# A change to a kernel

A Trainium2 kernel in raw Bass. Each change is traced through the code before it is run; then its result is given, and at the end why.

## The inputs

From the reference program:

~~~python
D_MODEL = 2048
BATCH = 1
SEQ = 256
DEPTH = 1
BRANCH_W = D_MODEL // 2
N_BRANCH = 3
RW_HEAD = 64
RW_HEADS = BRANCH_W // RW_HEAD
RW_DECAY_RANK = 64
RW_AAA_RANK = 64
RW_LN_EPS = 64e-5
RW_COLS = 4 * BRANCH_W + RW_DECAY_RANK + RW_AAA_RANK
SSD_HEAD = 64
SSD_HEADS = BRANCH_W // SSD_HEAD
SSD_GROUPS = 4
SSD_STATE = 128
SSD_CONV = 4
SSD_CHUNK = 128
SSD_XBC = BRANCH_W + 2 * SSD_GROUPS * SSD_STATE
SSD_COLS = BRANCH_W + SSD_XBC + SSD_HEADS
SSD_NORM_EPS = 1e-5
SC_CONV = 3
SC_COLS = 4 * BRANCH_W
GATE_COLS = N_BRANCH * D_MODEL
IN_COLS = RW_COLS + SSD_COLS + SC_COLS + GATE_COLS
NORM_EPS = 1e-6
kernel_name = "hybrid_rwkv7_mamba2_shortconv_gated_merge"
_drawn_inputs = setup_inputs
def setup_inputs(seed: int = 0) -> dict:
    key = jax.random.key(seed)
    ks = jax.random.split(key, 24)
    f32 = jnp.float32
    nrm = lambda k, shape, s: jax.random.normal(k, shape, f32) * s
    dt0 = jnp.exp(jax.random.uniform(ks[14], (DEPTH, SSD_HEADS), f32) * (np.log(0.1) - np.log(0.001)) + np.log(0.001))
    return {
        'x': nrm(ks[0], (BATCH, SEQ, D_MODEL), 1.0),
        'norm_w': 1.0 + nrm(ks[1], (DEPTH, D_MODEL), 0.05),
        'w_in': nrm(ks[2], (DEPTH, D_MODEL, IN_COLS), D_MODEL ** -0.5),
        'rw_mu': jax.random.uniform(ks[3], (DEPTH, RW_COLS), f32),
        'rw_w0': jax.random.uniform(ks[4], (DEPTH, BRANCH_W), f32, -6.0, 1.0),
        'rw_w2': nrm(ks[5], (DEPTH, RW_DECAY_RANK, BRANCH_W), 0.5 * RW_DECAY_RANK ** -0.5),
        'rw_a0': nrm(ks[6], (DEPTH, BRANCH_W), 0.5),
        'rw_a2': nrm(ks[7], (DEPTH, RW_AAA_RANK, BRANCH_W), 0.5 * RW_AAA_RANK ** -0.5),
        'rw_kk': 0.85 + nrm(ks[8], (DEPTH, BRANCH_W), 0.05),
        'rw_ka': 1.0 + nrm(ks[9], (DEPTH, BRANCH_W), 0.05),
        'rw_rk': nrm(ks[10], (DEPTH, RW_HEADS, RW_HEAD), 0.1),
        'rw_ln_w': 1.0 + nrm(ks[11], (DEPTH, BRANCH_W), 0.05),
        'rw_ln_b': nrm(ks[12], (DEPTH, BRANCH_W), 0.01),
        'ssd_conv_w': nrm(ks[13], (DEPTH, SSD_CONV, SSD_XBC), SSD_CONV ** -0.5),
        'ssd_conv_b': nrm(ks[15], (DEPTH, SSD_XBC), 0.01),
        'ssd_dt_bias': dt0 + jnp.log(-jnp.expm1(-dt0)),
        'ssd_a_log': jnp.log(jax.random.uniform(ks[16], (DEPTH, SSD_HEADS), f32, 1.0, 16.0)),
        'ssd_d': 1.0 + nrm(ks[17], (DEPTH, SSD_HEADS), 0.1),
        'ssd_norm_w': 1.0 + nrm(ks[18], (DEPTH, BRANCH_W), 0.05),
        'sc_conv_w': nrm(ks[19], (DEPTH, SC_CONV, BRANCH_W), SC_CONV ** -0.5),
        'w_branch': nrm(ks[20], (DEPTH, N_BRANCH, BRANCH_W, D_MODEL), BRANCH_W ** -0.5),
        'w_out': nrm(ks[21], (DEPTH, D_MODEL, D_MODEL), D_MODEL ** -0.5),
        'final_norm_w': 1.0 + nrm(ks[22], (D_MODEL,), 0.05),
    }
def setup_inputs(seed=0):
    import zlib
    import numpy as np
    out = dict(_drawn_inputs(seed))
    spreads = {}
    factors = {'rw_w2': 8.0,
     'rw_kk': 28.144,
     'rw_ka': 4.437,
     'rw_ln_w': 5.436,
     'rw_ln_b': 41.175,
     'ssd_conv_b': 8.0,
     'ssd_d': 2.846,
     'ssd_norm_w': 3.939}
    for name, (base, spread) in spreads.items():
        noise = np.random.default_rng([zlib.crc32(name.encode()), seed]).standard_normal(out[name].shape)
        drawn = base * np.exp(spread * noise) if base else spread * noise
        out[name] = __import__('jax').numpy.asarray(drawn.astype(out[name].dtype))
    for name, factor in factors.items():
        out[name] = (out[name] * factor).astype(out[name].dtype)
    return out
~~~

## The kernel

This version passes the check below. Parts that the changes do not touch are left out, as marked.

~~~python
from contextlib import ExitStack
import numpy as np
import concourse.bass as bass
from concourse import mybir
F32 = mybir.dt.float32
F32R = mybir.dt.float32r
ALU = mybir.AluOpType
ACT = mybir.ActivationFunctionType
AX = mybir.AxisListType
P = 128
D = 2048
T = 256
W = 1024
KT = D // P
CT = W // P
# ... lines 16 to 29 left out
CL = 64
NC = T // CL
CPB = P // CL
# ... lines 33 to 38 left out
ITER = 20
LAST = 12
# ... lines 41 to 47 left out
LAST_TILES = 6
MAIN_TILES = PRE_TILES + 7 * ITER_TILES + LAST_TILES
SLOTS = 2 * ITER
# ... lines 51 to 59 stand in the diff
    ctx = ExitStack()
    with ctx:
        def sb(name, shape, dt=F32):
            return ctx.enter_context(nc.sbuf_tensor(name, shape, dt))
# ... lines 64 to 72 left out
        ohi = sb("ohi", [P, CT, T], F32R)
        olo = sb("olo", [P, CT, T], F32R)
# ... lines 75 to 78 left out
        kdbd = work[:, 0:1024].rearrange("p (b w c n) -> p b w c n", b=2, w=2, c=CPB)
        uw = work[:, 1024:1536].rearrange("p (q n) -> p q n", q=4)
        yy = work[:, 1536:2048]
        s4 = work[:, 2048:4096].rearrange("p (q n) -> p q n", q=4)
        bc = work[:, 0:2048].rearrange("p (j t) -> p j t", j=8)
        lots = sb("lots", [P, 44, T])
        def lot(a, n=1):
            return lots[:, a, :] if n == 1 else lots[:, a:a + n, :]
        def flat(a, n):
            return lots[:, a:a + n, :].rearrange("p a t -> p (a t)")
        sh = lot(0, 4)
        gg = lot(4, 2)
# ... lines 91 to 97 left out
        ksq, nrm, rin, bon = (lot(n) for n in range(13, 17))
        lshift = lot(15)
        prow = lot(16).rearrange("p (a c) -> p a c", a=2)
        kr = flat(17, 2).rearrange("p (b w t) -> p b w t", b=2, w=2)
        tanhs = lot(19, 2)
        xs2, xst = lot(19), lot(20).rearrange("p (b n) -> p b n", b=2)
        sga, ls, lp = lot(21, 2), lot(23), lot(24)
        seg = flat(21, 3).rearrange("p (e n) -> p e n", e=2)
        vt = lot(25).rearrange("p (b n) -> p b n", b=2)
        xx = flat(26, 2)
        xx4 = xx.rearrange("p (b a n) -> p b a n", b=2, a=4)
# ... lines 109 to 115 stand in the diff
        knrm, krin = lot(11), lot(10)
        cv, cvt = lot(40), lot(41)
        yo, s2g = lot(30), lot(31)
# ... lines 119 to 125 left out
        scb = lot(35, 4)
        scc, scy, scf = lot(39), lot(40), lot(41)
        zp = lot(42, 2)
        sqs = lot(0, 8)
# ... lines 130 to 135 left out
        dskh = sb("dskh", [P, CT])
        ident = sb("ident", [P, P])
        mask4 = sb("mask4", [P, 4, P])
        m16s = sb("m16s", [P, P])
        m16b = lot(13)[:, 0:P]
# ... lines 141 to 146 stand in the diff
        lorat = sb("lorat", [P, 2, P])
        lr = sb("lr", [P, T])
        rowst = sb("rowst", [P, 24])
# ... lines 150 to 155 left out
        st = sb("st", [P, 2, NC, 64])
# ... lines 157 to 164 left out
        ps = ctx.enter_context(nc.psum_tensor("ps", [P, 8, 512], F32))
        A, B, C, E = (ps[:, n, :] for n in range(4, 8))
# ... lines 167 to 181 left out
        names = """f_sum z_ok kdbd_z const_z const_b const_m const_o prm_t prm_ok prm_d x_sq x_rt x_rs x_n x_tr h_hi h_lo ranks_sh lr_ok
            bc_s bc_th bc_ok sc_mm scm_ok dt_v dt_e dt_l dt_ae acs_ok
            dt_tr dat_ok shifted lora_mm tanh_wa sig_wa cum cum_prev exps kk_ok kk_sq kk_mm kk_max kk_rt kk_rin
# ... lines 185 to 191 stand in the diff
        block = ctx.enter_context(nc.Block())
        @block.sync
        def _(sp):
# ... lines 195 to 211 left out
            def load_lora(j):
                sp.dma_start(lorat[0:64, 0, :], rw_w2[0, :, bass.ds(j * P, P)]).then_inc(lora_in, 16)
                sp.dma_start(lorat[64:128, 1, :], rw_a2[0, :, bass.ds(j * P, P)]).then_inc(lora_in, 16)
# ... lines 215 to 283 left out
        def _(pool):
# ... lines 285 to 327 left out
                gp.tensor_tensor(scx[:, 2:2 + T], scb[:, 1, :], scb[:, 2, :], ALU.mult).then_inc(s["sc_cx"], 1)
                pool.wait_ge(s["yc_ok"], j + 1)
                gp.tensor_tensor(ysq, yc, yc, ALU.mult).then_inc(s["ysq_ok"], 1)
# ... lines 331 to 342 left out
            for j in range(CT):
                last = gp.tensor_tensor(sqs[:, j, :], o[:, 1, j, :], o[:, 1, j, :], ALU.mult)
            last.then_inc(s["sq_ok"], 1)
        @block.scalar
        def _(act):
# ... lines 348 to 392 left out
            def half_logits(j):
                act.wait_ge(s["lora_mm"], j + 1)
                sc.activation(tanhs[:, 0, :], A[:, 0:T], ACT.Tanh, scale=0.5, bias=halfb[:, bass.ds(j, 1)])
                sc.activation(tanhs[:, 1, :], C[:, 0:T], ACT.Tanh, scale=0.5,
                              bias=halfb[:, bass.ds(j + CT, 1)]).then_inc(s["tanh_wa"], 1)
            for c in range(PRE):
# ... lines 399 to 407 left out
                if c == 26:
                    act.wait_ge(s["dt_tr"], 1)
                    sc.activation(dat[:].rearrange("p w b h -> p (w b h)"), E[:, 0:64], ACT.Copy).then_inc(s["dat_ok"], 1)
                if c == 4:
                    act.wait_ge(s["const_m"], 1)
                    proj(0, 0, 2, pq[:, 0, 1:1 + T])
                    sc.activation(qq[:, 0, :], ps[:, 2, 0:T], ACT.Copy, scale=omm[:, 32:33]).then_inc(tile_out, 1)
# ... lines 415 to 417 left out
                if c % 4 == 0 and 8 <= c <= 20:
                    for t in range(2):
# ... lines 420 to 424 left out
                        sc.activation(cvt, cv, ACT.Tanh, scale=0.5).then_inc(s["bc_th"], 1)
                if c == 24:
                    act.wait_ge(s["ranks_sh"], 1)
                    sc.activation(lr[0:64, :], lshift[0:64, :], ACT.Tanh)
                    sc.activation(lr[64:128, :], lshift[64:128, :], ACT.Copy).then_inc(s["lr_ok"], 1)
# ... lines 430 to 451 left out
            def main(j, last):
                base = PRE + j * ITER
                strip0 = PRE_STRIPS + j * 5
                nchunks = LAST if last else ITER
                def split(c):
                    split_hi(base + c, c % RING, PRE // RING + j * (ITER // RING) + c // RING + 1)
                for t in range(2 * (LAST + GATES) if last else SLOTS):
# ... lines 459 to 473 left out
                    if t == 21:
                        act.wait_ge(s["shifted"], j * 4 + 4)
                        sc.activation(s2g, sh[:, 3, :], ACT.Tanh, scale=0.5).then_inc(s["g_th"], 1)
                    if t == 4:
# ... lines 478 to 480 left out
                        sc.activation(xx4[:, :, 0:4:3, :], cvk[:, :, 1, :].rearrange("p b (e n) -> p b e n", e=2),
                                      ACT.Copy).then_inc(s["vt_ok"], 1)
# ... lines 483 to 488 left out
                        op.then_inc(s["kdbd_ok"], 1)
                    if t == 8:
                        proj(strip0, 0, BANKS[0], xp[:, 3:3 + T]).then_inc(tile_out, 1)
                        proj(strip0, 1, BANKS[0] + 1, zp[:, 0, :])
                        sc.activation(zp[:, 1, :], ps[:, BANKS[0] + 1, 0:T], ACT.Tanh, scale=0.5).then_inc(tile_out, 1)
                    if t == 10:
                        act.wait_ge(s["acb_in"], j * 16 + 16)
                        for e in range(2):
                            for b in range(2):
                                op = sc.activation(seg[:, e, b * T:(b * T + T) if b == 0 else 384],
                                                   acb[:, e, b * P:T], ACT.Relu, scale=-1.0,
                                                   bias=dat[:, 0, b, bass.ds(2 * j + e, 1)])
# ... lines 501 to 510 stand in the diff
                                      scale=0.5).then_inc(s["xst_ok"], 1)
                    if t == 16:
                        proj(strip0 + 1, 0, BANKS[1], scb[:, 0, :]).then_inc(tile_out, 1)
                        proj(strip0 + 1, 1, BANKS[1] + 1, scb[:, 1, :]).then_inc(tile_out, 1)
                    if t == 15:
                        act.wait_ge(s["sol_tr"], j + 1)
                        for q in range(2, 4):
                            act.dma_start(tb[:, q, :, :], sol_2[8 * q:8 * q + 8, :, :, :]).then_inc(s["t_in"], 16)
# ... lines 519 to 524 stand in the diff
                    if t == V_P1 + 4:
                        act.wait_ge(s["yx_mm"], j + 1)
# ... lines 527 to 549 stand in the diff
                        shift_tile(j + 1, 0, t - 31, BANKS[3], strip0 + 3)
                    if t == 35 and not last:
                        kk_root(j + 1)
# ... lines 553 to 556 left out
            def split_merged(i):
                act.wait_ge(s["mt"], i + 1)
                src = ps[:, 4 + 2 * (i % 2):6 + 2 * (i % 2), :].rearrange("p a (k t) -> p (a k) t", k=2)
                sc.activation(hhi[:, 4 * i:4 * i + 4, :], src, ACT.Copy).then_inc(s["m_hi"], 1)
            for n in range(3):
                if n > 0:
                    base = MAIN_END + n * 4 * GATES
                    act.wait_ge(s["gn_ok"] if n == 1 else s["oa_ok"], CT)
                    act.wait_ge(chunk_used, base)
                    for half in range(2):
                        r = slice(4 * half, 4 * half + 4)
                        sc.activation(ohi[:, r, :], o[:, 2 - n, r, :], ACT.Copy).then_inc(s["osp_hi"], 1)
# ... lines 569 to 588 left out
            def outs(i, tail):
# ... lines 590 to 593 left out
                for b in range(2):
                    act.wait_ge(s["out_ok"], i * 2 + (b + 1))
                    sc.activation(sqd[:, b, :], xtok[:, b, bass.ds(i * OW, OW)], ACT.Square,
                                  accum_out=rowst[:, bass.ds(i + (8 + 4 * b), 1)]).then_inc(s["f_sq"], 1)
# ... lines 598 to 605 left out
            sc.activation(z[:, 1, 1024:D], z[:, 1, 1024:D], ACT.Copy, scale=rowst[:, 5:6]).then_inc(s["f_act"], 1)
# ... lines 607 to 609 left out
        def _(dve):
            v = nc.vector
            tt, ts, stt = v.tensor_tensor, v.tensor_scalar, v.scalar_tensor_tensor
            dve.wait_ge(s["const_m"], 1)
            for e in range(2):
                i = slice(64 - 64 * e, 128 - 64 * e)
# ... lines 616 to 621 stand in the diff
            v.reciprocal(rowst[:, 4:6], rowst[:, 2:4]).then_inc(s["x_rs"], 1)
            dve.wait_ge(s["x_rs"], 1)
            for b in range(2):
                ts(rdiag[:, b, :], ident[:], rowst[:, 4 + b:5 + b], None, ALU.mult).then_inc(s["x_n"], 1)
            dve.wait_ge(s["prm_ok"], 1)
            ts(omm[:], prm[:, MU:MU + 33], -1.0, 1.0, ALU.mult, ALU.add)
            ts(halfb[:], prm[:, W0:W0 + 16], 0.5, None, ALU.mult)
            def split_lo(c, slot, width=CW):
                dve.wait_ge(hi_done, c + 1)
                tt(wlo[:, slot, :, 0:width], raw[:, slot, :, 0:width], whi[:, slot, :, 0:width].bitcast(F32),
                   ALU.subtract).then_inc(lo_done, 1)
# ... lines 633 to 643 left out
            for k in range(KT):
                dve.wait_ge(s["h_hi"], k + 1)
                stt(hlo[:, k, :], ps[:, 4 + k % 4, 0:T], prm[:, NW + k:NW + k + 1], hhi[:, k, :].bitcast(F32),
                    ALU.mult, ALU.subtract).then_inc(s["h_lo"], 1)
# ... lines 648 to 650 left out
            ts(dskh[:], dsk[:], 0.5, None, ALU.mult).then_inc(s["prm_d"], 1)
            def shift(j, w):
                dve.wait_ge(tile_out, PRE_TILES + j * ITER_TILES - 3 + ORDER[w])
                stt(sh[:, w, :], pq[:, w, 0:T], prm[:, bass.ds(j + (MU + w * CT), 1)], qq[:, w, :], ALU.mult, ALU.add
                    ).then_inc(s["shifted"], 1)
            def shift_k(j):
                shift(j, 1)
                dve.wait_ge(s["shifted"], j * 4 + 1)
                ts(kk, sh[:, 1, :], prm[:, bass.ds(j + KK, 1)], None, ALU.mult).then_inc(s["kk_ok"], 1)
            def kk_floor(j):
                dve.wait_ge(s["kk_mm"], j + 1)
                ts(ksq, B[:, 0:T], 1e-24, None, ALU.max).then_inc(s["kk_max"], 1)
# ... lines 663 to 665 left out
            def decays(j):
                dve.wait_ge(s["tanh_wa"], j + 1)
                ts(sga, tanhs, 0.5, 0.5, ALU.mult, ALU.add).then_inc(s["sig_wa"], 1)
                dve.wait_ge(s["sig_wa"], j + 1)
                v.tensor_tensor_scan(ls, restart[:], sga[:, 0, :], 0.0, ALU.mult, ALU.add).then_inc(s["cum"], 1)
            for c in range(PRE):
# ... lines 672 to 681 left out
                if c == 4:
# ... lines 683 to 686 left out
                    stt(dts[:, 1, :], dts[:, 0, :], -1.0, dts[:, 0, :], ALU.mult, ALU.max).then_inc(s["dt_v"], 1)
                if c % 4 == 0 and 8 <= c <= 20:
                    for t in range(2):
# ... lines 690 to 693 left out
                        stt(bc[:, m, :], cvt, 1.0, cv, ALU.add, ALU.mult).then_inc(s["bc_ok"], 1)
                        dve.wait_ge(s["bc_ok"], m + 1)
                if c == 24:
                    dve.wait_ge(s["dt_e"], 1)
                    ts(dts[:, 3, :], dts[:, 2, :], 1.0, None, ALU.add).then_inc(s["dt_v"], 1)
                    dve.wait_ge(s["dt_v"], 2)
                    stt(dts[:, 1, :], dts[:, 3, :], -1.0, dts[:, 2, :], ALU.add, ALU.subtract).then_inc(s["dt_v"], 1)
# ... lines 701 to 703 left out
                    tt(dts[:, 2, :], dts[:, 1, :], dts[:, 5, :], ALU.mult).then_inc(s["dt_v"], 1)
                    dve.wait_ge(s["dt_v"], 5)
                    dve.wait_ge(s["dt_l"], 1)
                    tt(dts[:, 1, :], dts[:, 4, :], dts[:, 2, :], ALU.subtract).then_inc(s["dt_v"], 1)
                    dve.wait_ge(s["dt_v"], 6)
                    stt(dts[:, 5, :], dts[:, 0, :], 0.0, dts[:, 1, :], ALU.max, ALU.add).then_inc(s["dt_v"], 1)
                    dve.wait_ge(s["dt_v"], 7)
                    dve.wait_ge(s["dt_ae"], 1)
                    ts(dts[:, 3, :], dts[:, 5, :], dtc[:, 2:3], -1.0, ALU.mult, ALU.mult).then_inc(s["dt_v"], 1)
                    dve.wait_ge(s["dt_v"], 8)
                    v.tensor_tensor_scan(acs[:], ones[0:16, 0:1].broadcast_to([16, T]), dts[:, 3, :], 0.0,
                                         ALU.mult, ALU.add).then_inc(s["acs_ok"], 1)
                    for g in range(NG):
                        dve.wait_ge(s["sc_mm"], g + 1)
                        tt(scm[:, g, :], ps[:, 4 + g, 0:384], causal[:], ALU.mult).then_inc(s["scm_ok"], 1)
# ... lines 719 to 721 left out
            def gated(n, i):
                for b in range(2):
# ... lines 724 to 730 left out
                    if n == 0:
                        tt(m, sgt[:, b, :], ps[:, b, :], ALU.mult).then_inc(s["gy_ok"], 1)
                    else:
                        tt(gy[:, b, :], sgt[:, b, :], ps[:, b, :], ALU.mult).then_inc(s["gy_ok"], 1)
                        dve.wait_ge(s["gy_ok"], g + 1)
                        tt(m, m, gy[:, b, :], ALU.add).then_inc(s["mg_ok"], 1)
            def main(j, last):
                base = PRE + j * ITER
                nt = PRE_TILES + j * ITER_TILES
                nchunks = LAST if last else ITER
                def col(at):
                    return prm[:, bass.ds(j + at, 1)]
                def scores(b):
# ... lines 744 to 748 left out
                    tt(adt[:], ps[:, 4:6, 256:384], m16s[:].unsqueeze(1).broadcast_to([P, 2, P]), ALU.mult
                       ).then_inc(s["adt_ok"], 1)
# ... lines 751 to 753 left out
                    dve.wait_ge(s["adt_ok"], j * 2 + b + 1)
# ... lines 755 to 760 left out
                def solve_step(k):
# ... lines 762 to 767 left out
                    tt(prod, n.unsqueeze(2).broadcast_to([32, 2, k, k]), x, ALU.mult).then_inc(s["sol_p"], 1)
                    dve.wait_ge(s["sol_p"], j * 9 + k)
                    v.tensor_reduce(sol_t8[:, :, 33 * r + 1:33 * r + 1 + k], prod, AX.X, ALU.add).then_inc(s["sol_r"], 1)
                def solve_corner(k):
# ... lines 772 to 776 left out
                    tt(prod, left.unsqueeze(2).broadcast_to([32, 8, 8, 8]),
                       right.rearrange("p i t -> p t i").unsqueeze(1).broadcast_to([32, 8, 8, 8]), ALU.mult
                       ).then_inc(s["sol_p"], 1)
                    dve.wait_ge(s["sol_p"], j * 9 + k)
                    v.tensor_reduce(dst, prod, AX.X, ALU.add).then_inc(s["sol_r"], 1)
                def seg_times(e, b):
                    r = slice(0, T) if b == 0 else slice(T, 384)
                    return stt(seg[:, e, r].unsqueeze(1), seg[:, e, r].unsqueeze(1),
# ... lines 785 to 791 stand in the diff
                    if t == 0:
                        dve.wait_ge(s["kh_ok"], j + 1)
                        ts(k2, sga[:, 1, :], -1.0, col(KA), ALU.add, ALU.mult).then_inc(s["ka_t"], 1)
                        dve.wait_ge(s["ka_t"], j + 1)
                        stt(k2, k2, 1.0, sh[:, 1, :], ALU.add, ALU.mult).then_inc(s["k2_ok"], 1)
                    if t == 1:
                        dve.wait_ge(s["exps"], j + 1)
                        dve.wait_ge(s["k2_ok"], j + 1)
                        tt(kr[:, :, 1, :], sh[:, 0, :].rearrange("p (b t) -> p b t", b=2),
                           gg[:, 0, :].rearrange("p (b t) -> p b t", b=2), ALU.mult)
                        tt(kd, k2, gg[:, 1, :], ALU.mult)
# ... lines 803 to 806 left out
                        stt(bd, bv, -1.0, gg[:, 1, :], ALU.mult, ALU.mult).then_inc(s["prod_ok"], 1)
# ... lines 808 to 811 left out
                    if t == 22:
                        dve.wait_ge(s["shifted"], j * 4 + 4)
                        dve.wait_ge(s["g_th"], j + 1)
                        stt(s2g, s2g, 1.0, sh[:, 3, :], ALU.add, ALU.mult)
# ... lines 816 to 819 left out
                    if t == 17:
                        dve.wait_ge(s["t_in"], j * 64 + 64)
                        tt(tx.rearrange("p q w (h u) -> p (q w) h u", h=2),
                           tb[:].rearrange("p q w u -> p (q w) u").unsqueeze(2).broadcast_to([P, 8, 2, BLK]),
                           par[:].unsqueeze(1).broadcast_to([P, 8, 2, BLK]), ALU.mult).then_inc(s["tx_ok"], 1)
# ... lines 825 to 850 stand in the diff
                    if t == 9:
                        dve.wait_ge(s["n_in"], j * 64 + 64)
                        for k in range(1, 5):
# ... lines 854 to 872 left out
                    if t == 22:
                        dve.wait_ge(s["x_th"], j + 1)
                        stt(xs2, cvt, 1.0, cv, ALU.add, ALU.mult).then_inc(s["xs_ok"], 1)
                    if t == V_P1 + 1:
                        dve.wait_ge(s["rk_mm"], j + 1)
                        tt(bon, E[:, T:2 * T], sh[:, 2, :], ALU.mult).then_inc(s["bon_ok"], 1)
# ... lines 879 to 896 stand in the diff
                                dve.wait_ge(s["sc_s"], j * 3 + k)
                                op = stt(scy, scx[:, k:k + T], col(SCW + k * CT), scy, ALU.mult, ALU.add)
# ... lines 899 to 923 stand in the diff
                        ts(yo, yo, col(LNW), col(LNB), ALU.mult, ALU.add).then_inc(s["ln_v"], 1)
                        dve.wait_ge(s["ln_v"], j * 4 + 3)
                        tt(yo, yo, bon, ALU.add).then_inc(s["ln_v"], 1)
# ... lines 927 to 932 stand in the diff
            with dve.Fori(0, CT - 1) as j:
                main(j, False)
            main(CT - 1, True)
            gated(0, 0)
            def split_merged(i):
                r = slice(4 * i, 4 * i + 4)
                dve.wait_ge(s["m_hi"], i + 1)
                src = ps[:, 4 + 2 * (i % 2):6 + 2 * (i % 2), :].rearrange("p a (k t) -> p (a k) t", k=2)
                tt(hlo[:, r, :], src, hhi[:, r, :].bitcast(F32), ALU.subtract).then_inc(s["m_lo"], 1)
# ... lines 942 to 972 left out
            def outs(i, tail):
# ... lines 974 to 978 left out
                for b in range(2):
# ... lines 980 to 983 left out
                    tt(xtok[:, b, cols], ps[:, OUT_BANK[i] + b, :], xtok[:, b, cols], ALU.add).then_inc(s["out_ok"], 1)
                for b in range(2):
                    dve.wait_ge(s["out_ok"], i * 2 + (b + 1))
                    tt(z[:, b, cols], xtok[:, b, cols], fnw[:, cols], ALU.mult).then_inc(s["z_ok"], 1)
# ... lines 988 to 996 left out
            for b, half in ((0, 0), (0, 1), (1, 0)):
                part = z[:, b, half * 1024:(half + 1) * 1024]
                ts(part, part, rowst[:, 4 + b:5 + b], None, ALU.mult).then_inc(s["f_ok"], 1)
        @block.tensor
        def _(pe):
            mm, tr = nc.tensor.matmul, nc.tensor.transpose
# ... lines 1003 to 1005 left out
            tr(A[:, P:P + ROWS1], prow[0:ROWS1, 1, :], ident[0:ROWS1, 0:ROWS1]).then_inc(s["prm_t"], 1)
# ... lines 1007 to 1032 left out
            def norm_and_logits(j):
                pe.wait_ge(s["kk_sq"], j + 1)
                mm(B[:, 0:T], head1[:], ksq, start=True, stop=True).then_inc(s["kk_mm"], 1)
                pe.wait_ge(lora_in, j * 32 + 32)
                mm(A[:, 0:T], lorat[0:64, 0, :], lr[0:64, :], start=True, stop=True)
                mm(C[:, 0:T], lorat[64:128, 1, :], lr[64:128, :], start=True, stop=True).then_inc(s["lora_mm"], 1)
            x_by_channel(0, 8)
            for c in range(PRE):
# ... lines 1041 to 1049 left out
                if c == 22:
                    for g in range(NG):
# ... lines 1052 to 1054 left out
                        mm(ps[:, 4 + g, T:384], bg[:, P:T], cg[:, P:T], start=True, stop=True).then_inc(s["sc_mm"], 1)
# ... lines 1056 to 1065 left out
            def gate_half(n, i, y, b, first=False):
# ... lines 1067 to 1074 left out
                if y == GATE_Q and first:
                    pe.wait_ge(tile_out, MAIN_TILES)
                    pe.wait_ge(s["oc_ok"], CT)
# ... lines 1078 to 1104 left out
            def main(j, last):
# ... lines 1106 to 1108 left out
                def score(b):
                    for e in range(2):
# ... lines 1111 to 1115 left out
                        mm(dst[:, T:2 * T], bd[r, c], krb, start=True, stop=True).then_inc(s["score_mm"], 1)
                for t in range(2 * (LAST + GATES) if last else SLOTS):
# ... lines 1118 to 1124 left out
                    if t == 33 and not last:
                        pe.wait_ge(s["var_rt"], j + 1)
                        norm_and_logits(j + 1)
                    if t == 3:
                        pe.wait_ge(s["prod_ok"], j + 1)
                        for b in range(2):
                            tr(E[:, b * T:b * T + P], kd[:, b * P:(b + 1) * P], ident[:])
                            op = tr(E[:, b * T + P:b * T + T], bd[:, b * P:(b + 1) * P], ident[:])
                        op.then_inc(s["tr_kb"], 1)
# ... lines 1134 to 1160 stand in the diff
                                op = mm(B[r, 32 * q:32 * q + 32], s4[r, q, 2 * P + 32 * i:2 * P + 32 * i + 32], tx[r, q, 1, :],
                                        start=True, stop=True)
                        op.then_inc(s["p1_mm"], 1)
                    if t == V_P1 + 1:
                        pe.wait_ge(s["p1_ok"], j + 1)
                        for q in range(4):
                            for i in (0, 2, 3, 1):
                                r = slice(32 * i, 32 * i + 32)
                                if q == i == 0:
                                    mm(A[0:64, 0:32], p1[r, 0:2, :].rearrange("p q n -> p (q n)"), tx[r, q, 0, :],
# ... lines 1171 to 1174 left out
                    if t == V_P1 + 2:
                        pe.wait_ge(s["t32_ok"], j + 1)
                        pe.wait_ge(s["xv_ok"], j + 1)
# ... lines 1178 to 1194 left out
                    if t == V_P1 + 4:
                        pe.wait_ge(s["yx_ok"], j + 1)
                        for q in range(4):
                            for c in range(CPB):
# ... lines 1199 to 1202 left out
                                else:
                                    op = mm(B[w, n], t32[w, q, :], yy[w, n], start=False, stop=True, skip_group_check=True)
                        op.then_inc(s["uw_mm"], 1)
                    if t == V_P1 + 5:
                        pe.wait_ge(s["uw_ok"], j + 1)
                        for q in range(4):
                            r = slice(q * P, q * P + P)
                            mm(A[:, r], uw[:, q, :], s4[:, q, 3 * P:4 * P], start=q == 0, stop=False,
                               skip_group_check=True)
                        for q in range(4):
                            b, e = q // 2, q % 2
# ... lines 1214 to 1250 stand in the diff
                        pe.wait_ge(s["xs_ok"], j + 1)
                        pe.wait_ge(s["nm_ok"], j * 2 + 2)
# ... lines 1253 to 1259 stand in the diff
                            h = slice(64 * e, 64 * e + 64)
                            mm(E[h, T:2 * T], xst[:, 0, h], seg[:, e, 0:T], start=True, stop=False, skip_group_check=True)
# ... lines 1262 to 1271 stand in the diff
                main(j, False)
            main(CT - 1, True)
            for n in range(3):
# ... lines 1275 to 1336 left out
~~~

## The check

Each version is built for the chip and then run in the instruction-level simulator with its race detector on. The run must end, and the outputs must be finite and agree with the reference within bounds. A version can fail by a data race, a semaphore race, a deadlock, NaN or inf, wrong values, a read of memory that it has not written, or a refusal by the build. The simulator fills memory that was never written with NaN and refuses most reads of bytes that still belong to an earlier tile.

## Change 1, to the kernel above

~~~diff
--- before.py
+++ after.py
@@ -51,9 +51,9 @@
 AHEAD = 2
 ORDER = (1, 0, 2, 3)
 V_P1 = 17
-V_XT = 25
-V_YB = 27
-V_ST = V_P1 + 7
+V_ST = V_P1 + 6
+V_XT = V_ST + 1
+V_VAR = V_ST + NC
 def build_program(nc, x, norm_w, w_in, rw_mu, rw_w0, rw_w2, rw_a0, rw_a2, rw_kk, rw_ka, rw_rk, rw_ln_w, rw_ln_b,
                   ssd_conv_w, ssd_conv_b, ssd_dt_bias, ssd_a_log, ssd_d, ssd_norm_w, sc_conv_w, w_branch, w_out,
                   final_norm_w, out):
@@ -109,7 +109,7 @@
         yz = flat(26, 2).rearrange("p (q n) -> p q n", q=4)
         tx = lot(28).rearrange("p (q w n) -> p q w n", q=4, w=2)
         p1 = lot(29)[:, 0:P].rearrange("p (q n) -> p q n", q=4)
-        ys, yc, ysq = lot(28), lot(29), lot(12)
+        yc, ysq = lot(29), lot(12)
         rdiag = lot(17).rearrange("p (b t) -> p b t", b=2)
         fnw = flat(32, 8)
         z = flat(0, 16).rearrange("p (b n) -> p b n", b=2)
@@ -141,6 +141,7 @@
         par = sb("par", [P, 2, BLK])
         head1 = sb("head1", [P, P])
         ones = sb("ones", [P, P])
+        centre = sb("centre", [P, P])
         causal = sb("causal", [P, 384])
         restart = sb("restart", [P, T])
         eps3 = sb("eps3", [P, 3])
@@ -185,7 +186,7 @@
             kh_ok ka_t k2_ok rk_ok rk_mm bon_ok bv_ok prod_ok tr_vk tr_kb vt_ok kdbd_ok score_mm score_ok adt_ok
             ad_ok n_in sol_p sol_r sol_tr t_in tx_ok p1_mm p1_ok d_mm t32_ok
             xv_mm xv_ok u_mm u_ok yx_mm yx_ok uw_mm uw_ok yz_mm yz_ok z_in nm_mm
-            nm_ok state_mm state_ok y_mm ys_ok mean_mm yc_ok ysq_ok var_mm var_rt ln_v g_th oa_ok sc_cx sc_s sc_b sc_f oc_hi oc_ok x_s x_th xs_ok z2_ok x_tr2 xst_ok
+            nm_ok state_mm state_ok y_mm yc_ok ysq_ok var_mm var_rt ln_v g_th oa_ok sc_cx sc_s sc_b sc_f oc_hi oc_ok x_s x_th xs_ok z2_ok x_tr2 xst_ok
             acs_st acb_in seg_ok seg_e seg_g yb_mm ob_d ob_ok sq_ok gn_mm gn_rt gn_r gn_ok osp_hi osp_lo gy_ok
             mg_ok mt m_hi m_lo out_mm out_ok f_sq f_act f_rs f_ok stored"""
         s = {n: sem(n) for n in names.split()}
@@ -501,10 +502,6 @@
                         op.then_inc(s["seg_ok"], 1)
                         act.wait_ge(s["seg_ok"], j + 1)
                         sc.activation(seg, seg, ACT.Exp, scale=-1.0).then_inc(s["seg_e"], 1)
-                    if t == 9:
-                        act.wait_ge(s["xv_mm"], j + 1)
-                        sc.activation(xx4[:, :, 1:3, :], E[:, 0:T].rearrange("p (b e n) -> p b e n", b=2, e=2),
-                                      ACT.Copy).then_inc(s["xv_ok"], 1)
                     if t == V_XT + 1:
                         act.wait_ge(s["x_tr2"], j + 1)
                         sc.activation(xst.rearrange("p b n -> p (b n)"), E[:, 0:T], ACT.Copy,
@@ -519,6 +516,9 @@
                     if t == V_P1 + 1:
                         act.wait_ge(s["p1_mm"], j + 1)
                         sc.activation(p1, B[:, 0:P].rearrange("p (q n) -> p q n", q=4), ACT.Copy).then_inc(s["p1_ok"], 1)
+                        act.wait_ge(s["xv_mm"], j + 1)
+                        sc.activation(xx4[:, :, 1:3, :], C[:, 0:T].rearrange("p (b e n) -> p b e n", b=2, e=2),
+                                      ACT.Copy).then_inc(s["xv_ok"], 1)
                     if t == V_P1 + 3:
                         act.wait_ge(s["u_mm"], j + 1)
                         sc.activation(uu, B, ACT.Copy).then_inc(s["u_ok"], 1)
@@ -527,23 +527,23 @@
                         sc.activation(yy, A, ACT.Copy).then_inc(s["yx_ok"], 1)
                         act.wait_ge(s["x_s"], j * 4 + 4)
                         sc.activation(cvt, cv, ACT.Tanh, scale=0.5).then_inc(s["x_th"], 1)
-                    if t == V_P1 + 5:
+                    if t == V_P1 + 4:
                         act.wait_ge(s["uw_mm"], j + 1)
                         sc.activation(uw.rearrange("p q n -> p (q n)"), B, ACT.Copy).then_inc(s["uw_ok"], 1)
                     if t == 24:
                         proj(strip0 + 2, 0, BANKS[2], scb[:, 2, :]).then_inc(tile_out, 1)
                         proj(strip0 + 2, 1, BANKS[2] + 1, scb[:, 3, :])
                         sc.activation(scc, ps[:, BANKS[2] + 1, 0:T], ACT.Tanh, scale=0.5).then_inc(tile_out, 1)
-                    if t == V_P1 + 6:
+                    if t == V_P1 + 5:
                         act.wait_ge(s["yz_mm"], j + 1)
                         sc.activation(yz.rearrange("p q n -> p (q n)"), A, ACT.Copy).then_inc(s["yz_ok"], 1)
-                    if t == 32:
+                    if t == 28:
                         act.wait_ge(s["sc_f"], j + 1)
                         sc.activation(ohi[:, bass.ds(j, 1), :], scf.unsqueeze(1), ACT.Copy).then_inc(s["oc_hi"], 1)
-                    if t == V_ST + NC:
+                    if t == V_ST + NC - 1:
                         act.wait_ge(s["y_mm"], j + 1)
-                        sc.activation(ys, B[:, 0:T], ACT.Copy).then_inc(s["ys_ok"], 1)
-                    if t == V_ST + NC + 3:
+                        sc.activation(yc, B[:, 0:T], ACT.Copy).then_inc(s["yc_ok"], 1)
+                    if t == V_VAR + 1:
                         act.wait_ge(s["var_mm"], j + 1)
                         sc.activation(nrm, C[:, 0:T], ACT.Sqrt, scale=1.0 / 64, bias=eps3[:, 1:2]).then_inc(s["var_rt"], 1)
                     if t in (31, 32) and not last:
@@ -616,6 +616,7 @@
                 v.tensor_copy(st[i, e, :, :], ident[i, i].unsqueeze(1).broadcast_to([64, NC, 64]))
             v.tensor_copy(mask4[:, 3, :], mask4[:, 1, :])
             tt(mask4[:, 2, :], mask4[:, 0, :], m16s[:], ALU.subtract)
+            stt(centre[:], head1[:], -1.0 / 64, ident[:], ALU.mult, ALU.add)
             v.tensor_reduce(par[:].rearrange("p h u -> p (h u)"), m16b.rearrange("p (a n) -> p n a", a=4), AX.X, ALU.add
                             ).then_inc(s["const_o"], 1)
             dve.wait_ge(s["x_rt"], 1)
@@ -785,7 +786,7 @@
                                dat[:, 1, b, bass.ds(2 * j + e, 1)],
                                scm[:, bass.ds(j // 2, 1), r], ALU.mult, ALU.mult)
                 for t in range(2 * (LAST + GATES) if last else SLOTS):
-                    if t % 2 == 0 and t // 2 < nchunks and t != V_ST + 2:
+                    if t % 2 == 0 and t // 2 < nchunks and t != V_ST + 1:
                         split_lo(base + t // 2 + AHEAD, (t // 2 + AHEAD) % RING)
                     if t >= 2 * nchunks and t % 2 == 0:
                         gate_split(0, 0, t // 2 - nchunks + AHEAD)
@@ -825,26 +826,31 @@
                     if t == V_P1 + 2:
                         dve.wait_ge(s["d_mm"], j + 1)
                         tt(t32, A[:, 0:P].rearrange("p (q n) -> p q n", q=4), tx[:, :, 0, :], ALU.add).then_inc(s["t32_ok"], 1)
-                    if t == V_P1 + 6:
+                    if t == V_P1 + 5:
                         dve.wait_ge(s["yz_ok"], j + 1)
                         for e in range(2):
                             h = slice(64 * e, 64 * e + 64)
                             op = tt(yz[h, e:4:2, :], yz[h, e:4:2, :], kr[h, :, 1, :], ALU.add)
                         op.then_inc(s["z_in"], 1)
-                    if t == V_P1 + 7:
+                    if t == V_P1 + 6:
                         for b in range(2):
                             dve.wait_ge(s["nm_mm"], j * 2 + b + 1)
                             tt(nm[:, b], ps[:, 6 + b, 0:2 * CPB * 64].rearrange("p (e c n) -> p e c n", e=2, c=CPB),
                                ident[:].rearrange("p (e n) -> p e n", e=2).unsqueeze(2).broadcast_to([P, 2, CPB, 64]),
                                ALU.add).then_inc(s["nm_ok"], 1)
-                    if V_ST + 1 <= t < V_ST + NC:
-                        c = t - V_ST - 1
-                        dve.wait_ge(s["state_mm"], j * (NC - 1) + c + 1)
+                            if b == 0:
+                                for e in range(2):
+                                    h = slice(64 * e, 64 * e + 64)
+                                    op = ts(st[h, e, 1, :], C[h, T:T + 64], gg[h, 0, CL - 1:CL], None, ALU.mult)
+                                op.then_inc(s["state_ok"], 1)
+                    if V_ST + 1 <= t < V_ST + NC - 1:
+                        c = t - V_ST
+                        dve.wait_ge(s["state_mm"], j * (NC - 2) + c)
                         for e in range(2):
                             h = slice(64 * e, 64 * e + 64)
                             op = ts(st[h, e, c + 1, :], A[h, 0:64], gg[h, 0, CL * c + CL - 1:CL * c + CL], None, ALU.mult)
                         op.then_inc(s["state_ok"], 1)
-                    if t == V_ST + 2 and t // 2 < nchunks:
+                    if t == V_ST + 1 and t // 2 < nchunks:
                         split_lo(base + t // 2 + AHEAD, (t // 2 + AHEAD) % RING)
                     if t == 8:
                         stt(bon, sh[:, 0, :], col(RK), k2, ALU.mult, ALU.mult).then_inc(s["rk_ok"], 1)
@@ -879,18 +885,8 @@
                     if t == 20:
                         dve.wait_ge(tile_out, nt + 2)
                         stt(zp[:, 1, :], zp[:, 1, :], 1.0, zp[:, 0, :], ALU.add, ALU.mult).then_inc(s["z2_ok"], 1)
-                    if t == V_YB + 1:
-                        dve.wait_ge(s["yb_mm"], j + 1)
-                        stt(cv, xs2, dskh[:, bass.ds(j, 1)], E[:, T:2 * T], ALU.mult, ALU.add).then_inc(s["ob_d"], 1)
-                        dve.wait_ge(s["ob_d"], j + 1)
-                        dve.wait_ge(s["z2_ok"], j + 1)
-                        stt(o[:, 1, bass.ds(j, 1), :], cv.unsqueeze(1), 0.5, zp[:, 1:2, :], ALU.mult, ALU.mult
-                            ).then_inc(s["ob_ok"], 1)
-                    if t == V_ST + NC + 1:
-                        dve.wait_ge(s["mean_mm"], j + 1)
-                        stt(yc, C[:, 0:T], -1.0 / 64, ys, ALU.mult, ALU.add).then_inc(s["yc_ok"], 1)
-                    if t == 29:
-                        dve.wait_ge(s["ob_ok"], j + 1)
+                    if t == V_XT + 2:
+                        dve.wait_ge(s["xs_ok"], j + 1)
                         dve.wait_ge(s["sc_cx"], j + 1)
                         for k in range(3):
                             if k:
@@ -899,25 +895,22 @@
                             else:
                                 op = ts(scy, scx[:, 0:T], col(SCW), None, ALU.mult)
                             op.then_inc(s["sc_s"], 1)
-                    if t == 30:
                         stt(scc, scc, 1.0, scb[:, 3, :], ALU.add, ALU.mult)
                         dve.wait_ge(s["sc_s"], j * 3 + 3)
                         stt(scy, scy, 0.5, scb[:, 0, :], ALU.mult, ALU.mult).then_inc(s["sc_b"], 1)
                         dve.wait_ge(s["sc_b"], j + 1)
                         tt(scf, scy, scc, ALU.mult).then_inc(s["sc_f"], 1)
-                    if t == 31 and not last:
-                        shift_k(j + 1)
-                    if t == 33:
+                    if t == V_VAR + 1:
+                        dve.wait_ge(s["yb_mm"], j + 1)
+                        dve.wait_ge(s["sc_f"], j + 1)
+                        stt(cv, xs2, dskh[:, bass.ds(j, 1)], E[:, T:2 * T], ALU.mult, ALU.add).then_inc(s["ob_d"], 1)
+                        dve.wait_ge(s["ob_d"], j + 1)
+                        dve.wait_ge(s["z2_ok"], j + 1)
+                        stt(o[:, 1, bass.ds(j, 1), :], cv.unsqueeze(1), 0.5, zp[:, 1:2, :], ALU.mult, ALU.mult
+                            ).then_inc(s["ob_ok"], 1)
+                    if t == V_VAR + 2:
                         dve.wait_ge(s["var_rt"], j + 1)
                         v.reciprocal(rin, nrm).then_inc(s["ln_v"], 1)
-                    if t == 33 and not last:
-                        shift(j + 1, 0)
-                        kk_floor(j + 1)
-                    if t == 33:
-                        dve.wait_ge(s["oc_hi"], j + 1)
-                        tt(olo[:, bass.ds(j, 1), :], scf.unsqueeze(1), ohi[:, bass.ds(j, 1), :].bitcast(F32),
-                           ALU.subtract).then_inc(s["oc_ok"], 1)
-                    if t == 34:
                         dve.wait_ge(s["ln_v"], j * 4 + 1)
                         tt(yo, yc, rin, ALU.mult).then_inc(s["ln_v"], 1)
                         dve.wait_ge(s["ln_v"], j * 4 + 2)
@@ -927,6 +920,15 @@
                         dve.wait_ge(s["ln_v"], j * 4 + 4)
                         stt(o[:, 0, bass.ds(j, 1), :], yo.unsqueeze(1), 0.5, s2g.unsqueeze(1), ALU.mult, ALU.mult
                             ).then_inc(s["oa_ok"], 1)
+                    if t == 30:
+                        dve.wait_ge(s["oc_hi"], j + 1)
+                        tt(olo[:, bass.ds(j, 1), :], scf.unsqueeze(1), ohi[:, bass.ds(j, 1), :].bitcast(F32),
+                           ALU.subtract).then_inc(s["oc_ok"], 1)
+                    if t == 31 and not last:
+                        shift_k(j + 1)
+                    if t == 33 and not last:
+                        shift(j + 1, 0)
+                        kk_floor(j + 1)
                     if t == 35 and not last:
                         kk_recip(j + 1)
                         decays(j + 1)
@@ -1134,27 +1136,25 @@
                         score(0)
                         pe.wait_ge(s["shifted"], j * 4 + 3)
                         for b in range(2):
-                            tr(C[:, b * T:b * T + P], sh[:, 2, b * P:(b + 1) * P], ident[:])
+                            mm(C[:, b * T:b * T + P], sh[:, 2, b * P:(b + 1) * P], centre[:], start=True, stop=True)
+                        for b in range(2):
                             op = tr(C[:, b * T + P:b * T + T], kr[:, b, 0, :], ident[:])
                         op.then_inc(s["tr_vk"], 1)
                     if t == 5:
                         pe.wait_ge(s["score_ok"], j * 4 + 2)
                         pe.wait_ge(s["adt_ok"], j * 2 + 1)
                         score(1)
-                    if t == 7:
+                    if t == V_P1:
+                        pe.wait_ge(s["rk_ok"], j + 1)
+                        pe.wait_ge(s["kdbd_ok"], j + 1)
                         pe.wait_ge(s["score_ok"], j * 4 + 4)
-                        pe.wait_ge(s["adt_ok"], j * 2 + 2)
-                        pe.wait_ge(s["kdbd_ok"], j + 1)
+                        pe.wait_ge(s["tx_ok"], j + 1)
+                        mm(E[:, T:2 * T], head1[:], bon, start=True, stop=True).then_inc(s["rk_mm"], 1)
                         for q in range(4):
                             b, e = q // 2, q % 2
-                            op = mm(E[:, q * 64:q * 64 + 64], s4[:, q, 0:P], vt[:, b, 64 * e:64 * e + 64],
+                            op = mm(C[:, q * 64:q * 64 + 64], s4[:, q, 0:P], vt[:, b, 64 * e:64 * e + 64],
                                     start=True, stop=True)
                         op.then_inc(s["xv_mm"], 1)
-                    if t == V_P1:
-                        pe.wait_ge(s["rk_ok"], j + 1)
-                        pe.wait_ge(s["tx_ok"], j + 1)
-                        pe.wait_ge(s["xv_ok"], j + 1)
-                        mm(E[:, T:2 * T], head1[:], bon, start=True, stop=True).then_inc(s["rk_mm"], 1)
                         for q in range(4):
                             for i in range(4):
                                 r = slice(32 * i, 32 * i + 32)
@@ -1214,37 +1214,41 @@
                             r, h, i = slice(q * P, q * P + P), slice(64 * e, 64 * e + 64), slice(64 - 64 * e, 128 - 64 * e)
                             op = mm(A[i, r], vt[:, b, h], s4[:, q, P:2 * P], start=False, stop=q >= 2, skip_group_check=True)
                         op.then_inc(s["yz_mm"], 1)
-                    if t == V_P1 + 6:
                         pe.wait_ge(s["bon_ok"], j + 1)
                         for b in range(2):
                             for e in range(2):
                                 h = slice(64 * e, 64 * e + 64)
                                 mm(ps[:, 6 + b, e * P:e * P + P], uw[:, 2 * b + e, :], kdbd[:, b, 1, :, h],
                                    start=e == 0, stop=False, skip_group_check=True)
-                        for b in range(2):
                             for e in range(2):
                                 h = slice(64 * e, 64 * e + 64)
                                 op = mm(ps[64 - 64 * e:128 - 64 * e, 6 + b, e * P:e * P + P], vt[:, b, h], kdbd[:, b, 0, :, h],
                                         start=False, stop=e == 1, skip_group_check=True)
+                            if b == 0:
+                                for w in (1, 0):
+                                    for e in range(2):
+                                        h, i = slice(64 * e, 64 * e + 64), slice(64 - 64 * e, 128 - 64 * e)
+                                        op = mm(C[h, T:T + 64], kdbd[:, 0, w, 0, h], uw[:, e, i] if w else vt[:, 0, h],
+                                                start=False, stop=w == 0, skip_group_check=True)
                             op.then_inc(s["nm_mm"], 1)
-                    if V_ST <= t < V_ST + NC:
-                        c = t - V_ST
+                    if V_ST <= t < V_ST + NC - 1:
+                        c = t - V_ST + 1
                         b = c // CPB
-                        if c == 0:
-                            pe.wait_ge(s["nm_ok"], j * 2 + 2)
+                        pe.wait_ge(s["state_ok"], j * (NC - 1) + c)
+                        if c == 1:
                             pe.wait_ge(s["z_in"], j + 1)
                         else:
-                            pe.wait_ge(s["state_ok"], j * (NC - 1) + c)
-                        for e in range(2):
-                            if c < NC - 1:
+                            pe.wait_ge(s["nm_ok"], j * 2 + 2)
+                        if c < NC - 1:
+                            for e in range(2):
                                 op = mm(A[64 * e:64 * e + 64, 0:64], nm[:, b, e, c % CPB, :], st[:, e, c, :],
                                         start=True, stop=True)
-                        if c < NC - 1:
                             op.then_inc(s["state_mm"], 1)
-                        for e in range(2):
-                            u = slice(CL * (c % CPB), CL * (c % CPB) + CL)
-                            op = mm(B[64 * e:64 * e + 64, CL * c:CL * c + CL], st[:, e, c, :], yz[:, 2 * b + e, u],
-                                    start=True, stop=True)
+                        for g in (0, 1) if c == 1 else (c,):
+                            for e in range(2):
+                                u = slice(CL * (g % CPB), CL * (g % CPB) + CL)
+                                op = mm(B[64 * e:64 * e + 64, CL * g:CL * g + CL], st[:, e, g, :], yz[:, 2 * (g // CPB) + e, u],
+                                        start=True, stop=True)
                         if c == NC - 1:
                             op.then_inc(s["y_mm"], 1)
                     if t == V_XT:
@@ -1253,7 +1257,7 @@
                         for b in range(2):
                             op = tr(E[:, b * P:b * P + P], xs2[:, b * P:b * P + P], ident[:])
                         op.then_inc(s["x_tr2"], 1)
-                    if t == V_YB:
+                    if t == V_VAR:
                         pe.wait_ge(s["xst_ok"], j + 1)
                         pe.wait_ge(s["seg_g"], j + 1)
                         for e in range(2):
@@ -1262,10 +1266,6 @@
                             op = mm(E[h, T + P:2 * T], xst[:, 1, h], seg[:, e, T:384], start=False, stop=True,
                                     skip_group_check=True)
                         op.then_inc(s["yb_mm"], 1)
-                    if t == V_ST + NC:
-                        pe.wait_ge(s["ys_ok"], j + 1)
-                        mm(C[:, 0:T], head1[:], ys, start=True, stop=True).then_inc(s["mean_mm"], 1)
-                    if t == V_ST + NC + 2:
                         pe.wait_ge(s["ysq_ok"], j + 1)
                         mm(C[:, 0:T], head1[:], ysq, start=True, stop=True).then_inc(s["var_mm"], 1)
             with pe.Fori(0, CT - 1) as j:
~~~

### Trace

1. Hunks in order.
 - Constants: V_ST 24→23, V_XT 25→24, V_VAR=27 new, V_YB gone.
 - `ys` (lot 28) goes. `centre` is added at 512 B per partition. Semaphores `ys_ok` and `mean_mm` go.
 - ACT: the xv copy moves from t=9 on E to t=18 on C; uw to t=21; yz to t=22; oc_hi to t=28; `yc` is copied from B at t=26; var_rt is at t=28.
 - DVE: builds `centre`; split_lo exception is now t=24; z_in at t=22; nm plus the first state at t=23; states at t=24 and 25; short-conv at t=26; ob at t=28; norm at t=29; olo at t=30.
 - PE: v goes through `centre` into C; xv into C at t=17; nm plus first state into C, E at t=22; chunks at t=23..25; yb and var at t=27.

2. Constant `centre`. It is `head1*(-1/64)+ident`, symmetric if head1 is block ones, which the scale 1/64 in the variance supports. DVE has waited for `const_m`; the writer of head1 is left out, so its order cannot be confirmed. PE sees `centre` after later DVE increments such as `const_o` and `x_n`; its own waits on those are left out. Operands are F32 SBUF, legal for VectorE and TensorE.

3. Does centring v remove the mean of y? `mm(C[:, b*T:b*T+P], sh[:, 2, ...], centre[:])` gives v.T times centre: tokens by centred channels. xv, the v half of uw, yz and the states all come from `vt`. The key half is untouched, and `bon` still uses uncentred `sh[:, 2, :]`. y is linear in v along channels, so its head mean is zero up to rounding, and `yc` from B equals the former ys minus mean. The values hold.

4. Flags in bank C at t=3. Two matmuls with start=True, then two transposes, all in disjoint columns and none accumulating. The Trainium skill's PSUM page says first_mm clears bits, not data, so nothing is lost.

5. xv in C at t=17. `vt` and kr are copied out of C by ACT before kdbd in program order, and PE waits `kdbd_ok`; ACT is strict FIFO. The removed waits are `adt_ok` j*2+2 and `xv_ok`. The first protected A and B: `tx_ok` comes from DVE at t=17, behind adt. The second protected E, which xv no longer uses; E's last reader is kdbd, waited. Before nm overwrites C at t=22, `xv_ok` is waited at V_P1+2=19. That closes the overwrite.

6. First state, b=0. For e=0 a start=True matmul over all 128 partitions clears bank C. Then e=1 overwrites columns 128..255, and the vt matmuls accumulate. `mm(C[h, T:T+64], ..., start=False)` with w=1 finds clear bits and overwrites; w=0 adds. The halves are distinct quadrants. Formerly A = nm.T st[0], with st[0] identity on half i and, presumably, zero on half h (that fill is left out). This leaves kdbd[w=1,c=0].T uw[:, e, i] + kdbd[w=0,c=0].T vt[:, 0, h], exactly the new pair. Scaling by gg at column 63 matches c=0 of the former formula.

7. State counts, NC=4. state_mm per j: PE c=1,2, so 2 = NC-2. DVE t=24 waits 2j+1 and writes st[2] with gg column 127; t=25 waits 2j+2 and writes st[3] with column 191. state_ok per j: 1+2=3. PE waits 3j+1, 3j+2, 3j+3 at t=23, 24, 25. At j=7 the numbers are 22, 23, 24. Balanced.

8. Does c=1 read nm before it is written, `nm_ok` being waited only from c=2? It reads nm[:, 0]. `state_ok` 3j+1 is incremented by a DVE instruction issued after the b=0 nm write, and VectorE is strict FIFO. c=1 also waits `z_in`, which follows `yz_ok`, so A is free to write. A is rewritten at c=2 only after state_ok 3j+2, so DVE has read it.

9. Y in B. At c=1 chunks 0 and 1 are written, then 2 and 3; all start=True in separate columns. B's former reader uw is finished through `uw_ok`. `y_mm` rises once, after chunk 3. ACT then writes lot 29, whose p1 was read by PE earlier. Pool squares after `yc_ok`.

10. E and C later. x_tr2 at t=24 follows the c=2 wait on `nm_ok`, so nm in E is read. yb at t=27 waits `xst_ok`. var_mm overwrites C[:, 0:T] after both nm and state reads. No two engines are left on one bank.

11. Moved short-conv. scy is lot 40 = cv, scf is lot 41 = cvt. `wait_ge(s["xs_ok"], j + 1)` closes the reads of x in both. At t=28 ob overwrites cv after `sc_f`; scf in lot 41 survives until olo at t=30.

12. scc and scb[:,3] are written by ACT at t=24. The old wait on yb_mm ordered them through xst_ok; now they are read at t=26 before it. `sc_cx` comes from Pool after a tile_out wait that is left out, and DVE's split_lo at t=26 waits `hi_done`, whose ACT place is left out. Both plausibly cover it; the printed lines do not settle this.

13. yc_ok no longer comes from DVE. Could ACT's tanhs (lots 19, 20) overwrite xs2 before ob reads it at t=28? half_logits waits lora_mm, behind kk_sq, whose input kk comes from DVE's shift_k at t=31, after ob. Issued after ob on a FIFO engine, it orders the two, provided the unprinted kk_sq waits kk_ok.

14. Deadlock. PE 21 → ACT uw 21 → PE 22 → ACT yz 22 → DVE 22 z_in, then xs → DVE 23 → PE 23 → DVE 24 → PE 24 (x_tr2) → ACT 25, and PE 25 → ACT 26 → Pool → PE 27 → DVE and ACT 28 → DVE 29. oc_hi at 28 needs sc_f from DVE 26. ACT waits x_s before uw at t=21; x_s is produced in lines left out, and it was already due at that t. For the last j, t=24 skips the `split_lo` call under `t == V_ST + 1`, since 12<12 is false. No printed cycle.

15. Weighing. The arithmetic, counts and banks agree. The riskiest new access is c=1's early read of nm, closed by the state_ok wait behind it on DVE; the riskiest unprinted order is scc at t=26, which would be a data race. No failure follows from the printed lines, so the forecast is a pass.

Verdict before the run: it passes the check (chance of passing: 78 in 100).

### Result

The version passed the check.

## Why change 1 passed

A near version failed with a data race:

~~~text
RaceCondition: Single-core race (core 0)
READ(lots) without proper synchronization with prior op WRITE(lots) which is DVE instruction #186, but this READ is only synchronized with DVE instructions through #185.
Prior Instruction I-2966 : DVE TensorTensor out=[dt.float32@lots_set+2304:[[11264, 128], [1, 256]]] in=[dt.float32@ps_set+3072:[[4096, 128], [1, 256]], dt.float32@ident_set:[[128, 128], [64, 2], [0, 2], [1, 64]]] op=AluOpType.add  update:S[nm_ok]++1
[cut]
~~~

From that version to this one:

~~~diff
--- before.py
+++ after.py
@@ -836,4 +836,7 @@
                         for b in range(2):
                             dve.wait_ge(s["nm_mm"], j * 2 + b + 1)
+                            tt(nm[:, b], ps[:, 6 + b, 0:2 * CPB * 64].rearrange("p (e c n) -> p e c n", e=2, c=CPB),
+                               ident[:].rearrange("p (e n) -> p e n", e=2).unsqueeze(2).broadcast_to([P, 2, CPB, 64]),
+                               ALU.add).then_inc(s["nm_ok"], 1)
                             if b == 0:
                                 for e in range(2):
@@ -841,7 +844,4 @@
                                     op = ts(st[h, e, 1, :], C[h, T:T + 64], gg[h, 0, CL - 1:CL], None, ALU.mult)
                                 op.then_inc(s["state_ok"], 1)
-                            tt(nm[:, b], ps[:, 6 + b, 0:2 * CPB * 64].rearrange("p (e c n) -> p e c n", e=2, c=CPB),
-                               ident[:].rearrange("p (e n) -> p e n", e=2).unsqueeze(2).broadcast_to([P, 2, CPB, 64]),
-                               ALU.add).then_inc(s["nm_ok"], 1)
                     if V_ST + 1 <= t < V_ST + NC - 1:
                         c = t - V_ST
~~~

The tightest place is the early chunk. At `c == 1` PE waits `state_ok` and `z_in` but not `nm_ok`, and then reads `nm[:, b, e, c % CPB, :]` with b = 0. No wait there names nm. The order holds because the DVE writes `nm[:, 0]` first, then the two `ts` into `st[h, e, 1, :]`, and only the second carries `state_ok`. `wait_ge(s["state_ok"], j * (NC - 1) + c)` therefore also covers the nm write.

The near version placed the nm `tt` after those two `ts`. Its message names the write as a DVE TensorTensor from ps+3072, which is 6 × 512, so bank 6 and b = 0, with `nm_ok` as its update. The write is DVE instruction #186, and the reader is synchronized only through #185, likely the `ts` that raises `state_ok`. The reader is cut from the message; it is likely the `c == 1` matmul.

The rule comes from code and message together: a compute instruction's completion increment covers that instruction and earlier compute instructions of its engine, never a later one. The Trainium skill's TensorE page calls the VectorE queue strict FIFO. No chip run was made.

The trace in hindsight. The forecast was right. Step 8 decided it: it asked whether `c == 1` reads nm without `nm_ok`, and closed it by the nm write standing before the `state_ok` increment, which is the very difference to the near version. Recounted and sound: state counts (2 of `state_mm`, 3 of `state_ok` per j, ending 22, 23, 24), gg columns 63, 127, 191, and the last-j skip, 12 < 12. 

Steps 2, 6, 12, 13 and 14 rested partly on left-out lines: the writer of head1, the zero fill of st, the waits around `sc_cx` and `hi_done`, the wait before kk_sq, and the source of `x_s`. The pass settles these for the simulator and its inputs; the lines themselves remain unseen.

To carry over. When a consumer drops its own wait and relies on another semaphore of the same producer engine, check that every buffer it reads is written before the instruction that carries that increment. Swapping two producer blocks is enough to break it.
